# A change to a kernel

A Trainium2 kernel in raw Bass. Each change is traced through the code before it is run; then its result is given, and at the end why.

## The inputs

From the reference program:

~~~python
D_MODEL = 1024
BATCH = 1
SEQ = 256
DEPTH = 2
N_MEM = 256
ATT_GROUPS = ((128, 1), (512, 4), (2048, 16))
N_ATT_GROUPS = len(ATT_GROUPS)
ATT_HEADS = 4
ATT_HEAD_DIM = 128
ATT_WIDTH = ATT_HEADS * ATT_HEAD_DIM
Q_BLOCK = 128
HGRN_EXPAND = 128
HGRN_WIDTH = D_MODEL
HGRN_HEADS = HGRN_WIDTH // HGRN_EXPAND
HGRN_CHUNK = 64
D_FF = 2816
X_HEADS = 4
X_HEAD_DIM = D_MODEL // X_HEADS
ROPE_THETA = 10000.0
EPS = 1e-6
IN_SIZES = (N_ATT_GROUPS * ATT_WIDTH,) * 3 + (HGRN_WIDTH,) * 4 + (D_MODEL,) * 2
N_IN = sum(IN_SIZES)
HEAD_DIM = 64
D_MIX = D_MODEL
N_HEADS_A = 4
N_HEADS_B = 4
N_HEADS_C = D_MIX // HEAD_DIM - N_HEADS_A - N_HEADS_B
ROPE_DIM = HEAD_DIM // 4
ROPE_THETA_2 = 500000.0
MOBA_BLOCK = 256
MOBA_TOPK = 3
DSA_TOPK = 256
IDX_HEADS = 8
IDX_DIM = 64
N_MOD = 9
RMS_EPS = 1e-6
NEG = -1e30
D_IN = sum(SPLIT_SIZES)
_drawn_inputs = setup_inputs
def setup_inputs(seed=0):
    out = dict(first_inputs(seed))
    for name, value in second_inputs(seed + 1).items():
        if name != "x":
            out[name + "_2"] = value
    return out
def setup_inputs(seed=0):
    import zlib
    import numpy as np
    out = dict(_drawn_inputs(seed))
    spreads = {}
    factors = {'ffn1_norm': 3.086,
     'hgrn_head_norm': 4.608,
     'xattn_norm': 8.0,
     'mem_norm': 7.478,
     'ffn2_norm': 3.87,
     'qk_g_2': 8.0,
     'out_g_2': 4.01}
    for name, (base, spread) in spreads.items():
        noise = np.random.default_rng([zlib.crc32(name.encode()), seed]).standard_normal(out[name].shape)
        drawn = base * np.exp(spread * noise) if base else spread * noise
        out[name] = __import__('jax').numpy.asarray(drawn.astype(out[name].dtype))
    for name, factor in factors.items():
        out[name] = (out[name] * factor).astype(out[name].dtype)
    return out
~~~

## The kernel

This version passes the check below. Parts that the changes do not touch are left out, as marked.

~~~python
from contextlib import ExitStack
import numpy as np
import concourse.bass as bass
from concourse import mybir
F32 = mybir.dt.float32
F32R = mybir.dt.float32r
BF16 = mybir.dt.bfloat16
I32 = mybir.dt.int32
U8 = mybir.dt.uint8
ACT = mybir.ActivationFunctionType
ALU = mybir.AluOpType
AX = mybir.AxisListType
P = 128
T = 256
D = 1024
KD = D // P
DEPTH = 2
D_FF = 2816
CHUNKS = D_FF // T
EPS = 1e-6
GROUPS = ((128, 1), (512, 4), (2048, 16))
NG = len(GROUPS)
HEADS = 4
DH = 128
# ... lines 25 to 30 left out
TILE = 2048
FFN_TILES = 3 * CHUNKS
TWO_PI = 2 * np.pi
FFN_A = 0
MIX = FFN_A + FFN_TILES
# ... lines 36 to 42 left out
X_Q = M_KV1 + 6
X_O = X_Q + 4
FFN_B = X_O + 4
TILES_1 = FFN_B + FFN_TILES
HD = 64
HA, HB, HC = 4, 4, 8
# ... lines 49 to 68 stand in the diff
USES_2 = [(TILES_2 - j + RING - 1) // RING for j in range(RING)]
V1_FFN1, V1_MIX, V1_HEAD, V1_X, V1_MEM, V1_FFN2 = (KD * i for i in range(6))
V1_W = 6 * KD
V2_NORM, V2_OUT, V2_QK, V2_ADA = 0, 3 * KD, 4 * KD, 4 * KD + 4
V2_W = V2_ADA + 72
VEC_1 = 0
VEC_2 = VEC_1 + DEPTH * V1_W
VEC_LB = VEC_2 + DEPTH * V2_W
VEC_FIN = VEC_LB + DEPTH * KD
VEC_C = VEC_FIN + KD
VEC_INV = VEC_C + KD
VEC_W = VEC_INV + 1
# ... lines 81 to 90 left out
RUN = 64
class Chain:
    def __init__(self, eng, sem):
        self.eng, self.sem, self.n = eng, sem, 0
    def __call__(self, ins):
# ... lines 96 to 102 stand in the diff
        def sem(name):
            return ctx.enter_context(nc.semaphore(name))
        ring = sb("ring", [P, RING, TILE])
        x = sb("x", [P, KD, T])
        h = sb("h", [P, KD, T])
        mem = sb("mem", [P, KD, T])
        ffn_x_at = nc.sbuf_base
        qk = sb("qk", [P, 24, T])
        val = sb("val", [P, 2, NG * HEADS * DH])
        ffn_w_at = nc.sbuf_base
        hq = sb("hq", [P, KD, T])
        hk = sb("hk", [P, KD, T])
        hb = sb("hb", [P, KD, T])
        hi = sb("hi", [P, 2, D])
        a_hg = sb("a_hg", [P, HG, 3, P])
        att = sb("att", [P, HEADS, T])
        assert nc.sbuf_base - ffn_w_at == SPLITS * 2 * TILE * 4
        w_hi = nc.alloc_sbuf_tensor_at("w_hi", [P, SPLITS, TILE], F32R, offset=ffn_w_at)
        w_lo = nc.alloc_sbuf_tensor_at("w_lo", [P, SPLITS, TILE], F32R, offset=ffn_w_at + SPLITS * TILE * 4)
# ... lines 122 to 125 left out
        e_buf = [sb("e0", [P, KD, T]), sb("e1", [P, KD, T])]
        prob = [sb("prob0", [P, 9 * P]), sb("prob1", [P, 9 * P])]
        prob_t = sb("prob_t", [P, NG, 3 * P])
        con_sb = sb("con_sb", [P, C_W])
        vec_sb = sb("vec_sb", [P, VEC_W])
        lm = sb("lm", [P, LEVELS, P], U8)
        cos1 = sb("cos1", [P, T])
        sin1 = sb("sin1", [P, T])
        rope_a = sb("rope_a", [P, 2, T])
        rope_b = sb("rope_b", [P, 2, T])
# ... lines 136 to 142 stand in the diff
        small2 = sb("small2", [P, 2 * IDX])
        one = sb("one", [P, 1])
        eps = sb("eps", [P, 1])
        silu_c = sb("silu_c", [P, KD])
# ... lines 147 to 152 stand in the diff
        ident, ones = C(C_ID, P), C(C_ONE, P)
        loaded = [sem(f"slot_loaded{j}") for j in range(RING)]
        first = sem("tile_done")
        s = {"tile_done": first}
        for name in (
            "dve_chain", "act_chain", "pool_chain", "w_hi_ready", "w_lo_ready", "silu_done", "hidden_step", "prod_done", "x_ready", "sq_ready",
            "ss_ready", "var_ready", "rstd_ready", "h_ready", "evac_done", "forget_exp", "forget_ready", "log_ready",
            "cumsum_ready", "decay_arg", "decay_exp", "e_ready", "level_done", "level_used", "a_zeroed", "rot_done",
# ... lines 161 to 167 stand in the diff
            s[name] = sem(name)
        nums = [v.num for v in s.values()]
        layer_sems = range(min(nums), max(nums) + 1)
        S = type("S", (), s)
        def slot_wait(pe, l, block, p, m=0):
            j = p % RING
            if block == 1:
                before = l * (16 * USES_1[j]) + 16 * (p // RING + 1)
            else:
                before = l * (16 * USES_2[j]) + 16 * (DEPTH * USES_1[j] + p // RING + 1)
            pe.wait_ge(loaded[j], before + m * 16 if not isinstance(m, int) else before)
        def block_w(p, k, n):
            return ring[:, p % RING, k * T + n * P:k * T + (n + 1) * P]
        def project(pe, l, block, p, bank, src, m=0, start=True):
            slot_wait(pe, l, block, p, m)
            for n in range(2):
                for k in range(KD):
                    mm = nc.tensor.matmul(ps[:, bank, n * T:(n + 1) * T], block_w(p, k, n), src[:, k, :],
                                          start=(k == 0), stop=(k == KD - 1))
            mm.then_inc(S.tile_done, 1)
        def project_tok(pe, l, block, p, bank, src):
            slot_wait(pe, l, block, p)
# ... lines 190 to 194 left out
            mm.then_inc(S.tile_done, 1)
        def stream_in(sp, l, tiles, base, last_layer):
            full = tiles // RING
            with sp.Fori(1, full) as g:
                for j in range(RING):
                    sp.wait_ge(S.tile_done, g * RING + (j - RING + 1))
                    sp.dma_start(ring[:, j, :], tile_at(g * RING + l * tiles + (base + j))).then_inc(loaded[j], 16)
            for p in range(full * RING, tiles):
                sp.wait_ge(S.tile_done, p - RING + 1)
                sp.dma_start(ring[:, p % RING, :], tile_at(l * tiles + (base + p))).then_inc(loaded[p % RING], 16)
            def ahead(l):
                for j in range(RING):
                    last = (tiles - 1 - j) // RING * RING + j
                    sp.wait_ge(S.tile_done, last + 1)
                    sp.dma_start(ring[:, j, :], tile_at(l * tiles + (base + tiles + j))).then_inc(loaded[j], 16)
# ... lines 210 to 217 left out
        def norm_act(act, chain, n, x_count, sq, src=x, between=None):
            for half in range(2):
                if x_count:
                    act.wait_ge(S.x_ready, x_count)
# ... lines 222 to 228 left out
        def norm_pe(pe, n, sq):
# ... lines 230 to 233 left out
            mm.then_inc(S.ss_ready, 1)
# ... lines 235 to 238 left out
        def rstd_dve(dve, chain, n):
            dve.wait_ge(S.ss_ready, n + 1)
            nc.vector.tensor_scalar(var[:], ps[:, 0, 0:T], 1.0 / D, EPS, ALU.mult, ALU.add).then_inc(S.var_ready, 1)
            dve.wait_ge(S.rstd_ready, n + 1)
            refine(chain, rstd[:], var[:])
        def norm_dve(dve, chain, n, x_count, gain, shift=None, src=x, dst=h, split=False, stats=True, between=None):
            if x_count:
                dve.wait_ge(S.x_ready, x_count)
            for k in range(KD):
                ins = nc.vector.tensor_scalar(dst[:, k, :], src[:, k, :], gain[:, k:k + 1], None, ALU.mult)
            chain(ins)
            if between:
                between()
            if stats:
                rstd_dve(dve, chain, n)
            for half in range(2):
                part = dst[:, 4 * half:4 * half + 4, :]
                ins = nc.vector.tensor_tensor(part, part, rstd[:].unsqueeze(1).broadcast_to([P, 4, T]), ALU.mult)
                if shift is not None:
                    chain(ins)
                    for k in range(4 * half, 4 * half + 4):
                        ins = nc.vector.tensor_scalar(dst[:, k, :], dst[:, k, :], shift[:, k:k + 1], None, ALU.add)
                if split:
                    chain(ins)
                    hi_, lo = (b[:, 4 * half:4 * half + 4, :] for b in (h_hi, h_lo))
                    chain(nc.vector.tensor_copy(hi_, part))
                    ins = nc.vector.tensor_tensor(lo, part, hi_.bitcast(F32), ALU.subtract)
                ins.then_inc(S.h_ready, 1)
        def triple(out, hi_w, lo_w, hi_x, lo_x, start, stop, group=False):
# ... lines 268 to 271 left out
        def ffn_pe(pe, p0, f, n):
            def split_wait(t, m):
                pe.wait_ge(S.w_lo_ready, count(f, t, m))
            def gate_up(i, t, bank, m, inputs=None):
                for which, done in ((0, S.silu_done), (1, S.prod_done)):
                    pe.wait_ge(done, i + (CHUNKS * f + 1))
# ... lines 278 to 286 left out
                    mm.then_inc(S.tile_done, 1)
            def down(i, t, buf, m):
                pe.wait_ge(S.prod_done, i + (CHUNKS * f + 3))
                split_wait(t, m)
                for k in range(2):
                    for d in range(KD):
                        w = slice(k * D + d * P, k * D + (d + 1) * P)
# ... lines 294 to 296 left out
                mm.then_inc(S.tile_done, 1)
            for b in range(4):
                nc.tensor.matmul(ps[:, 4 + b, :], zeros[:, 0:P], zeros[:], start=True, stop=True)
            pe.wait_ge(S.h_ready, 2 * n + 1)
            gate_up(0, 0, 0, 0, inputs=2 * n + 2)
            with pe.Fori(0, CHUNKS // 2) as m:
                for b in range(2):
                    t = 2 + 3 * b
# ... lines 305 to 310 stand in the diff
        def done(p0, t, m):
            return p0 + t + 1 if isinstance(m, int) else m * RING + (p0 + t + 1)
        def first_high(act, l, block, p0, tiles=range(SPLITS)):
            for t in tiles:
                slot_wait(act, l, block, p0 + t)
                nc.scalar.activation(w_hi[:, t, :], ring[:, (p0 + t) % RING, :], ACT.Copy).then_inc(S.w_hi_ready, 1)
        def ffn_act(act, l, block, p0, f):
            def split(t, m):
                if isinstance(m, int) and t >= FFN_TILES:
                    return
                act.wait_ge(S.tile_done, done(p0, t - SPLITS, m))
                slot_wait(act, l, block, p0 + t, m)
                nc.scalar.activation(w_hi[:, t % SPLITS, :], ring[:, (p0 + t) % RING, :],
                                     ACT.Copy).then_inc(S.w_hi_ready, 1)
            def silu(t, b, m):
                act.wait_ge(S.tile_done, done(p0, t, m))
                nc.scalar.activation(g_buf[b], ps[:, b, :], ACT.Silu).then_inc(S.silu_done, 1)
# ... lines 328 to 351 left out
        def ffn_dve(dve, p0, f, split_before):
            def split(t, m):
                low_split(dve, p0, f, t, m)
            def gated(i, t, b, m):
                dve.wait_ge(S.silu_done, i + (CHUNKS * f + 3))
                dve.wait_ge(S.tile_done, done(p0, t, m))
# ... lines 358 to 383 left out
        def residual(dve, p_last, bank, scale):
            for b in range(4):
                dve.wait_ge(S.tile_done, p_last(b) + 1)
                if isinstance(scale, float):
                    part = x[:, 2 * b:2 * b + 2, :].rearrange("p k t -> p (k t)")
                    nc.vector.scalar_tensor_tensor(out=part, in0=ps[:, bank + b, :], scalar=scale, in1=part,
                                                   op0=ALU.mult, op1=ALU.add).then_inc(S.x_ready, 1)
                else:
# ... lines 392 to 395 left out
                    ins.then_inc(S.x_ready, 1)
        with nc.Block() as block:
            @block.sync
            def _(sp):
                sp.dma_start(con_sb[:], con[:, 0:C_W]).then_inc(S.load, 16)
                sp.dma_start(vec_sb[:], vec).then_inc(S.load, 16)
                sp.dma_start(pos_i[:], pos.broadcast_to([P, T])).then_inc(S.load, 16)
                sp.dma_start(e_buf[1][:].rearrange("p k t -> p (k t)")[:, 0:LEVELS * P], lmask).then_inc(S.load, 16)
                sp.dma_start(mem[:], mem_t.rearrange("(k p) t -> p k t", p=P)).then_inc(S.load, 16)
                sp.dma_start(x[:], x_t.rearrange("(k p) t -> p k t", p=P)).then_inc(S.load, 16)
                for j in range(RING):
                    sp.dma_start(ring[:, j, :], stream[j]).then_inc(loaded[j], 16)
                sp.wait_ge(S.load, 96)
            @block.gpsimd
            def _(pool):
                nc.gpsimd.memset(zeros[:], 0.0)
# ... lines 412 to 417 left out
            def _(act):
                chain = Chain(act, S.act_chain)
                act.wait_ge(S.load, 96)
                act.wait_ge(S.vec_ready, 1)
                norm_act(act, chain, 0, 0, e_buf[0], mem)
                act.wait_ge(S.decay_arg, 1)
                nc.scalar.activation(lb[:], lb[:], ACT.Exp).then_inc(S.decay_exp, 1)
# ... lines 425 to 430 stand in the diff
                dve.wait_ge(S.load, 96)
                nc.vector.tensor_copy(lm[:].rearrange("p a b -> p (a b)"),
                                      e_buf[1][:].rearrange("p k t -> p (k t)")[:, 0:LEVELS * P])
                rstd_dve(dve, chain, 0)
                nc.vector.tensor_tensor(mem[:], mem[:], rstd[:].unsqueeze(1).broadcast_to([P, KD, T]), ALU.mult)
                lbv = vec_sb[:, VEC_LB:VEC_LB + DEPTH * KD].rearrange("p (l k) -> p l k", l=DEPTH)
                top = small[:, 0:KD]
                chain(nc.vector.tensor_tensor(top, lbv[:, 0, :], lbv[:, 1, :], ALU.max))
                nc.vector.tensor_tensor(lb[:], lbv, top.unsqueeze(1).broadcast_to([P, DEPTH, KD]),
                                        ALU.subtract).then_inc(S.decay_arg, 1)
                dve.wait_ge(S.decay_exp, 1)
                chain(nc.vector.tensor_tensor(top, lb[:, 0, :], lb[:, 1, :], ALU.add))
                chain(nc.vector.reciprocal(top, top))
                chain(nc.vector.tensor_tensor(lb[:], lb[:], top.unsqueeze(1).broadcast_to([P, DEPTH, KD]), ALU.mult))
                chain(nc.vector.tensor_tensor(lb[:, 1, :], lb[:, 0, :], lb[:, 1, :], ALU.add))
# ... lines 446 to 454 left out
                for table, quarter in ((sin1, 0.0), (cos1, 0.25)):
# ... lines 456 to 458 left out
                    chain(nc.vector.scalar_tensor_tensor(out=table[:], in0=turn, scalar=-c1, in1=ang,
                                                         op0=ALU.mult, op1=ALU.add))
                    for c in (c2, c3):
                        chain(nc.vector.scalar_tensor_tensor(out=table[:], in0=turn, scalar=-c, in1=table[:],
                                                             op0=ALU.mult, op1=ALU.add))
                    chain(nc.vector.tensor_scalar(table[:], table[:], quarter * TWO_PI, None, ALU.add))
                    pi = float(np.nextafter(np.float32(np.pi), np.float32(0)))
# ... lines 466 to 473 left out
            v = buf[:].rearrange("p k (g two c) -> p (k g) two c", two=2, c=half)
            return v[:, :, 0, :], v[:, :, 1, :]
# ... lines 476 to 483 stand in the diff
                if n >= 3:
                    pe.wait_ge(S.evac_done, n - 2)
# ... lines 486 to 590 left out
            pe.wait_ge(S.o_ready, 1)
# ... lines 592 to 600 left out
            for j in range(2):
                p = M_YA + j
                slot_wait(pe, l, 1, p)
# ... lines 604 to 608 left out
                mm.then_inc(S.tile_done, 1)
# ... lines 610 to 622 left out
            pe.wait_ge(S.x_ready, 8)
# ... lines 624 to 649 left out
            def x_weigh(hd):
                pe.wait_ge(S.pt_ready, HEADS + hd + 1)
                pt = prob_t[:].rearrange("p a b -> p (a b)")
                for dt in range(2):
                    for kt in range(2):
                        c = hd * XHD + dt * P
                        mm = nc.tensor.matmul(ps[:, hd, dt * T:(dt + 1) * T], val[:, kt, c:c + P],
# ... lines 657 to 666 left out
            pe.wait_ge(S.att_ready, 2 * HEADS)
            for b in range(4):
                project(pe, l, 1, X_O + b, 4 + b, e_buf[1])
# ... lines 670 to 681 stand in the diff
                src = ps[:, bank, :]
                if len(out.shape) == 3:
                    src = src.rearrange("p (a t) -> p a t", a=2)
                nc.scalar.activation(out, src, func, scale=scale).then_inc(S.evac_done, 1)
# ... lines 686 to 696 left out
            for i in range(LEVELS + 1):
                for n in (2 * i, 2 * i + 1):
                    dst = qk[:, 2 * n:2 * n + 2, :] if n < 12 else val[:, :, (n - 12) * T:(n - 11) * T]
# ... lines 700 to 790 left out
        def one_dve(dve, l):
            chain = Chain(dve, S.dve_chain)
            dve.sem_inc(S.prod_done, 2)
            chain(nc.vector.tensor_copy(v_now[:, 0:V1_W], vec_sb[:, bass.ds(l * V1_W + VEC_1, V1_W)]))
            chain(nc.vector.tensor_copy(lb_now[:, 1, :], lb[:].rearrange("p l k -> p (l k)")[:, bass.ds(l * KD, KD)]))
            nc.vector.tensor_scalar(lb_now[:, 0, :], lb_now[:, 1, :], -1.0, 1.0, ALU.mult, ALU.add)
            nc.vector.memset(small[:, 15:16], 0.0).then_inc(S.vec_ready, 1)
            norm_dve(dve, chain, 0, 0, v_now[:, V1_FFN1:V1_FFN1 + KD], split=True,
                     between=lambda: first_low(dve, FFN_A, 0, (0,)))
# ... lines 800 to 805 stand in the diff
            for hd in range(HG):
                ins = nc.vector.tensor_scalar(hk[:, hd, :], hk[:, hd, :], lb_now[:, 0, hd:hd + 1],
                                              lb_now[:, 1, hd:hd + 1], ALU.mult, ALU.add)
            chain(ins)
            nc.vector.tensor_scalar(hb[:], hk[:], 2.0 ** -64, None, ALU.max).then_inc(S.forget_ready, 1)
            chain(nc.vector.tensor_scalar(hk[:], hk[:], -1.0, 1.0, ALU.mult, ALU.add))
# ... lines 812 to 815 left out
            nc.vector.tensor_tensor_scan(b_flat, keep, b_flat, 0.0, ALU.mult, ALU.add).then_inc(S.cumsum_ready, 1)
            dve.wait_ge(S.cumsum_ready, 1)
            def args(i):
# ... lines 819 to 825 left out
                if half == 2 * RUN:
                    e = e_buf[i % 2][:].rearrange("p k (c n) -> p k c n", n=RUN)
                    b = hb[:].rearrange("p k (c n) -> p k c n", n=RUN)
                    end = [b[:, :, c, RUN - 1:RUN].broadcast_to([P, KD, RUN]) for c in range(3)]
# ... lines 830 to 833 left out
                    nc.vector.tensor_tensor(e[:, :, 0, :], e[:, :, 0, :], end[1], ALU.add).then_inc(S.decay_arg, 1)
# ... lines 835 to 849 left out
            def gather(i):
                if i == 0:
                    dve.wait_ge(S.a_zeroed, 1)
                for g in range(2):
# ... lines 854 to 857 left out
                    else:
                        src = ps[:, 4 + 2 * g:6 + 2 * g, :].rearrange("p b (a two t) -> p (b a) two t", a=2, two=2)
# ... lines 860 to 884 left out
            nc.vector.tensor_scalar(hq_flat, ps[:, 4:8, :].rearrange("p b t -> p (b t)"), 1.0 / P, EPS,
                                    ALU.mult, ALU.add).then_inc(S.o_var, 1)
# ... lines 887 to 895 left out
            ins.then_inc(S.o_ready, 1)
# ... lines 897 to 926 left out
            for hd in range(HEADS):
                parts = ((ps[:, 4, 0:3 * P], 0, 3 * P),
# ... lines 929 to 934 left out
            for b in range(4):
                dve.wait_ge(S.tile_done, M_YB + b + 1)
                part = e_buf[0][:, 2 * b:2 * b + 2, :].rearrange("p k t -> p (k t)")
                nc.vector.scalar_tensor_tensor(out=part, in0=part, scalar=1.0, in1=ps[:, 4 + b, :],
                                               op0=ALU.add, op1=ALU.mult).then_inc(S.yb_used, 1)
            dve.wait_ge(S.yb_used, 4)
            for j in range(2):
                dve.wait_ge(S.tile_done, M_YA + j + 1)
                part = e_buf[1][:, 4 * j:4 * j + 4, :].rearrange("p k t -> p (k t)")
                nc.vector.scalar_tensor_tensor(out=part, in0=part, scalar=1.0,
                                               in1=ps[:, 2 * j:2 * j + 2, :].rearrange("p b t -> p (b t)"),
                                               op0=ALU.add, op1=ALU.mult).then_inc(S.ya_used, 1)
                dve.wait_ge(S.ya_used, j + 1)
                nc.vector.tensor_tensor(part, part, e_buf[0][:, 4 * j:4 * j + 4, :].rearrange("p k t -> p (k t)"),
                                        ALU.add).then_inc(S.merged, 1)
            residual(dve, lambda b: M_OUT + b, 0, 0.5)
            norm_dve(dve, chain, 2, 8, v_now[:, V1_X:V1_X + KD])
# ... lines 952 to 963 left out
            first_low(dve, FFN_B, 1, range(SPLITS))
            residual(dve, lambda b: X_O + b, 4, 1.0)
# ... lines 966 to 972 stand in the diff
                part = qk[:, 2 * n:2 * n + 2, :]
                pool.wait_ge(S.evac_done, 12 + n + 1)
                if n >= 1:
                    pool.wait_ge(S.rope_done, n)
                nc.gpsimd.tensor_tensor(rope_a[:], part, cos1[:].unsqueeze(1).broadcast_to([P, 2, T]),
# ... lines 978 to 980 left out
                nc.gpsimd.tensor_tensor(part, rope_a[:], rope_b[:], ALU.add).then_inc(S.rope_done, 1)
            pool.wait_ge(S.scores_done, HEADS)
            pool.wait_ge(S.vec_ready, 1)
            for k in range(KD):
# ... lines 985 to 990 stand in the diff
                def _(sp):
                    stream_in(sp, l, TILES_1, 0, False)
# ... lines 993 to 1005 left out
        with nc.Block() as block:
            @block.sync
            def _(sp):
                sp.dma_start(con_sb[:, C_OWN:C_W], con[:, C_OWN + C_NEXT:C_W + C_NEXT]).then_inc(S.load, 16)
                sp.wait_ge(S.load, 16)
            @block.tensor
            def _(pe):
# ... lines 1013 to 1019 stand in the diff
                rstd_dve(dve, Chain(dve, S.dve_chain), 0)
                for k in range(KD):
                    nc.vector.scalar_tensor_tensor(out=x[:, k, :], in0=x[:, k, :],
                                                   scalar=vec_sb[:, VEC_FIN + k:VEC_FIN + k + 1], in1=rstd[:],
# ... lines 1024 to 1032 left out
        m8 = hb[:].rearrange("p k t -> p (k t)")[:, 6 * P:6 * P + 16]
        relu = e_buf[0][:].rearrange("p k t -> p (k t)").rearrange("p (u n) -> p u n", u=4)
        st = a_hg[:].rearrange("p a b c -> p (a b c)").rearrange("p (u n) -> p u n", u=8)
# ... lines 1036 to 1060 stand in the diff
            def tile(n):
                p = Z_QI + n
                if n >= 3:
                    pe.wait_ge(S.evac_done, n - 2)
                if n == 2:
                    slot_wait(pe, l, 2, p)
# ... lines 1067 to 1075 left out
                    mm.then_inc(S.tile_done, 1)
# ... lines 1077 to 1080 left out
            def head_sums(j):
                pe.wait_ge(S.head_sq, j - NORMED + 1)
                pe.wait_ge(S.rot_scaled, j)
                nc.tensor.matmul(ps[:, 3, :], C(C_BD, P),
                                 e_buf[1][:, 2 * (j - NORMED):2 * (j - NORMED) + 2, :].rearrange("p k t -> p (k t)"),
                                 start=True, stop=True).then_inc(S.head_ss, 1)
            def rotate(j):
                at, n = ropes[j]
                if j >= NORMED:
                    pe.wait_ge(S.head_ready, j - NORMED + 1)
# ... lines 1091 to 1109 left out
            for u, (qt, heads) in enumerate(units):
                pe.wait_ge(S.ki_ready, 1)
# ... lines 1112 to 1147 left out
            def sums(c):
# ... lines 1149 to 1154 left out
                nc.tensor.matmul(ps[:, 2, P:T], ones, ll[:, T:3 * P], start=False, stop=True,
# ... lines 1156 to 1158 left out
            def weigh(n, w, v, bank, ready, used, done):
# ... lines 1160 to 1163 left out
                nc.tensor.matmul(ps[r, bank, 0:T], val[:, 0, v:v + HD], w[:, 0:T], start=True, stop=False,
                                 skip_group_check=True)
                nc.tensor.matmul(ps[r, bank, P:T], val[:, 1, v:v + HD], w[:, T:3 * P], start=False, stop=True,
                                 skip_group_check=True).then_inc(done, 1)
            for n in range(HEADS_2 + 1):
# ... lines 1169 to 1176 stand in the diff
                    sums(i)
                    weigh(i, pt2[:, i % 2, :], i * HD, 7, S.pt_ready, S.att_ready, S.pv_done)
                    weigh(i, st[:, 6 + i % 2, :], (HEADS_2 + i) * HD, 3, S.a_ready, S.o_copied, S.o_done)
            for b in range(4):
# ... lines 1181 to 1183 left out
                    pe.wait_ge(S.pt_ready, HEADS_2)
                mm = nc.tensor.matmul(ps[:, 4 + b, :], C(C_BD, P),
                                      e_buf[0][:, 2 * b:2 * b + 2, :].rearrange("p k t -> p (k t)"),
# ... lines 1187 to 1201 stand in the diff
                    pe.wait_ge(S.sq_ready, 5 + k // 4 + 1)
                mm = nc.tensor.matmul(ps[:, 0, 0:T], ones, e_buf[0][:, k, :], start=(k == 0), stop=(k == KD - 1))
            mm.then_inc(S.ss_ready, 1)
        def two_act(act, l):
            chain = Chain(act, S.act_chain)
            act.sem_inc(S.silu_done, 2)
# ... lines 1208 to 1213 stand in the diff
                act.wait_ge(S.tile_done, p + 1)
                src = ps[:, n % 3, :].rearrange("p (a t) -> p a t", a=2)
                if n == 2:
                    nc.scalar.activation(fq[0:HD, 4, :], ps[0:HD, 2, 0:T], ACT.Copy)
                    nc.scalar.activation(w_idx[:], ps[:, 2, T:T + 2 * IDX], ACT.Copy).then_inc(S.evac_done, 1)
                elif n < 2:
                    nc.scalar.activation(fq[:, 2 * n:2 * n + 2, :], src, ACT.Copy).then_inc(S.evac_done, 1)
                elif n < 7:
# ... lines 1222 to 1224 left out
                    nc.scalar.activation(e_buf[1][:, 2 * (n - 3):2 * (n - 3) + 2, :], src,
                                         ACT.Square).then_inc(S.head_sq, 1)
                    nc.scalar.activation(fq[:, at:at + 2, :], src, ACT.Copy).then_inc(S.evac_done, 1)
                elif n < 11:
                    nc.scalar.activation(val[:, :, (n - 7) * T:(n - 6) * T], src, ACT.Copy).then_inc(S.evac_done, 1)
                else:
                    at = 13 + 2 * (n - 11)
                    nc.scalar.activation(fq[:, at:at + 2, :], src, ACT.Copy).then_inc(S.evac_done, 1)
            def head_rstd(j):
                i = j - NORMED
                act.wait_ge(S.head_var, i + 1)
                part = e_buf[1][:, 2 * i:2 * i + 2, :]
                chain(nc.scalar.activation(part, e_buf[0][:, 2 * i:2 * i + 2, :], ACT.Ln))
                nc.scalar.activation(part, part, ACT.Exp, scale=-0.5).then_inc(S.head_rs, 1)
# ... lines 1239 to 1241 left out
            nc.scalar.activation(fq[HD:P, 4, :], fq[0:HD, 4, :], ACT.Copy).then_inc(S.ki_ready, 1)
# ... lines 1243 to 1245 left out
            act.wait_ge(S.head_ready, N_ROPE - NORMED)
# ... lines 1247 to 1296 left out
        def two_dve(dve, l):
            chain = Chain(dve, S.dve_chain)
            dve.sem_inc(S.prod_done, 2)
            chain(nc.vector.tensor_copy(v_now[:], vec_sb[:, bass.ds(l * V2_W + VEC_2, V2_W)]))
# ... lines 1301 to 1326 stand in the diff
                if j >= NORMED:
                    i = j - NORMED
                    vv, rr = (e[:, 2 * i:2 * i + 2, :].rearrange("p k t -> p (k t)") for e in e_buf)
                    dve.wait_ge(S.head_ss, i + 1)
                    nc.vector.tensor_scalar(vv, ps[:, 3, :], 1.0 / HD, EPS, ALU.mult, ALU.add).then_inc(S.head_var, 1)
                    dve.wait_ge(S.head_rs, i + 1)
# ... lines 1333 to 1336 left out
                    nc.vector.scalar_tensor_tensor(out=part, in0=part, scalar=v_now[:, g:g + 1],
                                                   in1=e_buf[1][:, 2 * i:2 * i + 2, :].rearrange("p k t -> p (k t)"),
                                                   op0=ALU.mult, op1=ALU.mult).then_inc(S.head_ready, 1)
# ... lines 1340 to 1348 left out
            for u, (qt, heads) in enumerate(units):
                dve.wait_ge(S.relu_ready, u + 1)
                part = score[:, 0:P] if qt == 0 else score[:, P:3 * P]
                for i, j in enumerate(heads):
                    w = w_idx[:, qt * IDX + j:qt * IDX + j + 1]
                    src = relu[:, u % 4, unit_cols(qt, i)]
# ... lines 1355 to 1378 left out
            def soften(n):
# ... lines 1380 to 1384 left out
                nc.vector.scalar_tensor_tensor(out=p[:, 0:3 * P], in0=ps[:, 4 + n % 2, 0:3 * P], scalar=HD ** -0.5,
                                               in1=mask, op0=ALU.mult, op1=ALU.add).then_inc(S.scores_read, 1)
# ... lines 1387 to 1397 left out
            for n in range(HEADS_2 + 1):
                if n < HEADS_2:
                    soften(n)
                    dve.wait_ge(S.z_done, n + 1)
                    nc.vector.scalar_tensor_tensor(out=st[:, n % 2, :], in0=ps[:, n % 2, 0:3 * P], scalar=HD ** -0.5,
                                                   in1=C(C_M3, 3 * P), op0=ALU.mult,
                                                   op1=ALU.add).then_inc(S.zm_ready, 1)
# ... lines 1405 to 1408 left out
                    nc.vector.scalar_tensor_tensor(out=st[:, 4 + n % 2, :], in0=st[:, n % 2, :], scalar=0.0,
                                                   in1=st[:, 2 + n % 2, :], op0=ALU.max,
                                                   op1=ALU.add).then_inc(S.l_ready, 1)
# ... lines 1412 to 1420 left out
            nc.vector.tensor_scalar(vv, ps[:, 4:8, :].rearrange("p b t -> p (b t)"), 1.0 / HD, EPS,
                                    ALU.mult, ALU.add).then_inc(S.o_var, 1)
            dve.wait_ge(S.o_rstd, 1)
            refine(chain, rr, vv)
            for k in range(KD):
                ins = nc.vector.scalar_tensor_tensor(out=hk[:, k, :], in0=hk[:, k, :],
# ... lines 1427 to 1443 stand in the diff
                if j >= NORMED:
                    pool.wait_ge(S.head_ready, j - NORMED + 1)
# ... lines 1446 to 1449 left out
                nc.gpsimd.tensor_tensor(rope_a[0:r, 0:n, :], part,
                                        con_sb[0:r, C_COS:C_COS + T].unsqueeze(1).broadcast_to([r, n, T]),
                                        ALU.mult).then_inc(S.pool_chain, 1)
                pool.wait_ge(S.pool_chain, j + 1)
# ... lines 1454 to 1459 stand in the diff
                def _(sp):
                    stream_in(sp, l, TILES_2, DEPTH * TILES_1, True)
# ... lines 1462 to 1524 left out
def by_columns(w):
    n = w.shape[1] // T
    return w.reshape(KD, P, n, T).transpose(2, 1, 0, 3).reshape(n, P, TILE)
def by_ffn(gate, up, down):
    g, u = by_columns(gate), by_columns(up)
    d = down.reshape(CHUNKS, 2, P, D).transpose(0, 2, 1, 3).reshape(CHUNKS, P, TILE)
    tiles = [g[0], u[0]]
    for i in range(1, CHUNKS):
        tiles += [g[i], u[i], d[i - 1]]
    return tiles + [d[CHUNKS - 1]]
def layer_one(a, l):
# ... lines 1536 to 1540 left out
    tiles = by_ffn(gu[:, :D_FF], gu[:, D_FF:], a["ffn1_w_down"][l])
    for part in (fb, qb, ib, q, k, v, og, ga, gb, a["w_hgrn_branch"][l]):
        tiles += list(by_columns(part))
    tiles += list(a["w_att_branch"][l].reshape(HEADS, P, 2, 512).transpose(2, 1, 0, 3).reshape(2, P, TILE))
    kv = list(by_columns(a["xattn_wkv"][l]))
    tiles += kv[:2] + list(by_columns(a["w_mix_out"][l])) + kv[2:]
    tiles += list(by_columns(a["xattn_wq"][l])) + list(by_columns(a["xattn_wo"][l]))
    gu = a["ffn2_w_gu"][l]
    tiles += by_ffn(gu[:, :D_FF], gu[:, D_FF:], a["ffn2_w_down"][l])
    assert len(tiles) == TILES_1
    return tiles
def layer_two(a, l):
# ... lines 1553 to 1555 left out
    part, at = {}, 0
    for name, size in zip(names, sizes):
        part[name] = w[:, at:at + size]
# ... lines 1559 to 1572 stand in the diff
def vectors(a):
    cols = []
    for l in range(DEPTH):
        cols += [columns(a[n][l]) for n in ("ffn1_norm", "mix_norm", "hgrn_head_norm", "xattn_norm", "mem_norm",
                                            "ffn2_norm")]
    for l in range(DEPTH):
        cols += [columns(a["norm_g_2"][l]).reshape(P, 3 * KD), columns(a["out_g_2"][l])]
        cols += [np.concatenate([a["qk_g_2"][l].T] * 2, axis=0)]
        cols += [columns(a["b_ada_2"][l])]
    cols += [columns(a["hgrn_lower_bounds"]).reshape(P, DEPTH * KD), columns(a["final_norm"])]
    cols += [columns(a["c_2"][0])]
    inv = np.float32(10000.0) ** (-np.arange(0, DH, 2, dtype=np.float32) / np.float32(DH))
    cols += [np.concatenate([inv, inv]).astype(np.float32)[:, None]]
    out = np.concatenate(cols, axis=1)
    assert out.shape[1] == VEC_W
    return np.ascontiguousarray(out)
def kernel(**inputs):
    import concourse.bacc as bacc
    from concourse.bass_utils import run_bass_kernel_spmd as run
    a = {k: np.asarray(v) for k, v in inputs.items()}
    tiles = []
    for l in range(DEPTH):
        tiles += layer_one(a, l)
# ... lines 1596 to 1604 stand in the diff
    args = [nc.dram_tensor(n, v.shape, mybir.dt.from_np(v.dtype), kind="ExternalInput").ap()
            for n, v in arrays.items()]
    args.append(nc.dram_tensor("out_t", (D, T), F32, kind="ExternalOutput").ap())
    program(nc, *args)
    r = run(nc, [arrays], core_ids=[0])
    return np.ascontiguousarray(r.results[0]["out_t"].T)[None]
~~~

## The check

Each version is built for the chip and then run in the instruction-level simulator with its race detector on. The run must end, and the outputs must be finite and agree with the reference within bounds. A version can fail by a data race, a semaphore race, a deadlock, NaN or inf, wrong values, a read of memory that it has not written, or a refusal by the build. The simulator fills memory that was never written with NaN and refuses most reads of bytes that still belong to an earlier tile.

## Change 1, to the kernel above

~~~diff
--- before.py
+++ after.py
@@ -49,20 +49,18 @@
 IDX = 8
 ROPE_DIM = 16
 TOPK = min(256, T // 4)
-ADA = 0
-N_FRONT = KD
-N_MID = 3 * KD // 2
-N_LATE = 2 * KD
-FFN_C = ADA + N_FRONT
-ADA_MID = FFN_C + FFN_TILES
-Z_QI = ADA_MID + N_MID
+ADA_TILES = 9 * D // T
+PER_FFN = CHUNKS
+ADA_SLOTS = 4 * DEPTH * PER_FFN
+MODS = 9 * KD
+FFN_C = 0
+Z_QI = FFN_C + FFN_TILES
 Z_KI = Z_QI + 2
 Z_B = Z_KI + 1
 Z_A = Z_B + 2
 Z_V = Z_A + 2
 Z_C = Z_V + 4
-Z_LATE = Z_C + 4
-Z_O = Z_LATE + N_LATE
+Z_O = Z_C + 4
 FFN_D = Z_O + 4
 TILES_2 = FFN_D + FFN_TILES
 USES_1 = [(TILES_1 - j + RING - 1) // RING for j in range(RING)]
@@ -96,7 +94,7 @@
         self.n += 1
         ins.then_inc(self.sem, 1)
         self.eng.wait_ge(self.sem, self.n)
-def program(nc, x_t, mem_t, pos, stream, vec, con, lmask, out):
+def program(nc, x_t, mem_t, pos, stream, ada, vec, con, lmask, out):
     with ExitStack() as ctx:
         def sb(name, shape, dt=F32):
             return ctx.enter_context(nc.sbuf_tensor(name, shape, dt))
@@ -136,7 +134,8 @@
         rstd = sb("rstd", [P, T])
         var = sb("var", [P, T])
         v_now = sb("v_now", [P, V2_W])
-        mod = sb("mod", [P, 72])
+        mod = sb("mod", [P, MODS])
+        mod_sum = sb("mod_sum", [P, 2 * ADA_SLOTS])
         lb = sb("lb", [P, DEPTH, KD])
         lb_now = sb("lb_now", [P, 2, KD])
         small = sb("small", [P, 16])
@@ -147,6 +146,7 @@
         zeros = sb("zeros", [P, 512], BF16)
         pos_i = sb("pos_i", [P, T], I32)
         g_buf = [prob[0][:, 0:512], prob[1][:, 0:512]]
+        ada_acc = val[:].rearrange("p a v -> p (a v)")[:, 0:PER_FFN * T].rearrange("p (u n) -> p u n", n=T)
         ps = ctx.enter_context(nc.psum_tensor("ps", [P, 8, 512], F32))
         def C(at, n):
             return con_sb[:, at:at + n]
@@ -161,7 +161,7 @@
             "rot_scaled", "rope_done", "o_done", "o_copied", "o_ss", "o_var", "o_rstd", "o_ready", "scores_done",
             "scores_read", "max_ready", "exp_ready", "probs_ready", "pt_done", "pt_ready", "pv_done",
             "att_ready", "yb_used", "ya_used", "merged", "mem_ready", "store", "load", "vec_ready",
-            "ada_done", "mod_ready", "head_sq", "head_ss", "head_var", "head_rs", "head_ready", "ki_ready",
+            "ada_loaded0", "ada_loaded1", "ada_step", "ada_done", "ada_summed", "mod_ready", "head_sq", "head_ss", "head_var", "head_rs", "head_ready", "ki_ready",
             "logit_done", "relu_ready", "relu_used", "mask_ready", "z_done", "zm_ready", "soft_ready",
             "l_ready", "cum_done", "arg_ready", "a_ready", "wi_ready", "last",
         ):
@@ -305,6 +305,42 @@
                     gate_up(2 * m + (1 + b), t, (1 + b) % 2, m)
                     down(2 * m + b, t + 2, b, m)
             down(CHUNKS - 1, FFN_TILES - 1, (CHUNKS - 1) % 2, 0)
+        def ada_pool(pool, l, first, done, step, free):
+            def load(i):
+                pool.dma_start(e_buf[(i + 1) % 2][:].rearrange("p k t -> p (k t)"),
+                               ada[bass.ds(l * (2 * PER_FFN) + (first + i), 1)].rearrange("o p n -> p (o n)")
+                               ).then_inc((S.ada_loaded0, S.ada_loaded1)[(i + done) % 2], 16)
+            def product(i):
+                w = e_buf[(i + 1) % 2]
+                pool.wait_ge((S.ada_loaded0, S.ada_loaded1)[(i + done) % 2], 16 * ((done + i) // 2 + 1))
+                at = step + 3 * i
+                nc.gpsimd.tensor_tensor(w[:], w[:], silu_c[:].unsqueeze(2).broadcast_to([P, KD, T]),
+                                        ALU.mult).then_inc(S.ada_step, 1)
+                pool.wait_ge(S.ada_step, at + 1)
+                nc.gpsimd.tensor_tensor(w[:, 0:4, :], w[:, 0:4, :], w[:, 4:8, :], ALU.add).then_inc(S.ada_step, 1)
+                pool.wait_ge(S.ada_step, at + 2)
+                nc.gpsimd.tensor_tensor(w[:, 0:2, :], w[:, 0:2, :], w[:, 2:4, :], ALU.add).then_inc(S.ada_step, 1)
+                pool.wait_ge(S.ada_step, at + 3)
+                nc.gpsimd.tensor_tensor(ada_acc[:, i, :], w[:, 0, :], w[:, 1, :], ALU.add).then_inc(S.ada_done, 1)
+            for i in range(2):
+                free(i)
+                load(i)
+            for i in range(PER_FFN):
+                product(i)
+                if i + 2 < PER_FFN:
+                    pool.wait_ge(S.ada_done, done + i + 1)
+                    load(i + 2)
+        def ada_pe(pe, done):
+            pe.wait_ge(S.ada_done, done + PER_FFN)
+            for i in range(PER_FFN):
+                for n in range(2):
+                    mm = nc.tensor.matmul(ps[:, 1, 2 * i + n:2 * i + n + 1], ada_acc[:, i, n * P:(n + 1) * P],
+                                          ones[:, 0:1], start=True, stop=True)
+            mm.then_inc(S.ada_summed, 1)
+        def ada_dve(dve, l, chain, first, n):
+            dve.wait_ge(S.ada_summed, n)
+            chain(nc.vector.tensor_copy(mod_sum[:, bass.ds(l * (4 * PER_FFN) + 2 * first, 2 * PER_FFN)],
+                                        ps[:, 1, 0:2 * PER_FFN]))
         def count(f, t, m):
             c = FFN_TILES * f + t + 1
             return c if isinstance(m, int) else m * RING + c
@@ -425,6 +461,7 @@
                 act.wait_ge(S.rot_scaled, 1)
                 nc.scalar.activation(sin1[:], sin1[:], ACT.Sin)
                 nc.scalar.activation(cos1[:], cos1[:], ACT.Sin)
+                nc.scalar.activation(silu_c[:], vec_sb[:, VEC_C:VEC_C + KD], ACT.Silu)
             @block.vector
             def _(dve):
                 chain = Chain(dve, S.dve_chain)
@@ -476,8 +513,8 @@
         def one_pe(pe, l):
             norm_pe(pe, 0, e_buf[0])
             ffn_pe(pe, FFN_A, 0, 0)
-            norm_wait = 4
-            pe.wait_ge(S.x_ready, norm_wait)
+            ada_pe(pe, 0)
+            pe.wait_ge(S.x_ready, 4)
             norm_pe(pe, 1, e_buf[0])
             pe.wait_ge(S.h_ready, 4)
             for n in range(12):
@@ -670,12 +707,14 @@
             pe.wait_ge(S.x_ready, 12)
             norm_pe(pe, 3, e_buf[0])
             ffn_pe(pe, FFN_B, 1, 3)
+            ada_pe(pe, PER_FFN)
         def one_act(act, l):
             chain = Chain(act, S.act_chain)
             act.sem_inc(S.silu_done, 2)
             norm_act(act, chain, 0, 0, e_buf[0], between=lambda: first_high(act, l, 1, FFN_A, (0,)))
             first_high(act, l, 1, FFN_A, range(1, SPLITS))
             ffn_act(act, l, 1, FFN_A, 0)
+            act.wait_ge(S.ada_done, PER_FFN)
             norm_act(act, chain, 1, 4, e_buf[0])
             def evac(p, out, bank, func=ACT.Copy, scale=1.0):
                 act.wait_ge(S.tile_done, p + 1)
@@ -800,6 +839,7 @@
             ffn_dve(dve, FFN_A, 0, 1)
             residual(dve, lambda b: FFN_A + FFN_TILES - 1, 4, 0.5)
             norm_dve(dve, chain, 1, 4, v_now[:, V1_MIX:V1_MIX + KD])
+            ada_dve(dve, l, chain, 0, 1)
             dve.wait_ge(S.evac_done, 4)
             chain(nc.vector.tensor_scalar(hk[:], hk[:], 1.0, None, ALU.add))
             chain(nc.vector.reciprocal(hk[:], hk[:]))
@@ -966,7 +1006,14 @@
             norm_dve(dve, chain, 3, 12, v_now[:, V1_FFN2:V1_FFN2 + KD], split=True)
             ffn_dve(dve, FFN_B, 1, SPLITS)
             residual(dve, lambda b: FFN_B + FFN_TILES - 1, 4, 0.5)
+            ada_dve(dve, l, chain, PER_FFN, 2)
         def one_pool(pool, l):
+            def free_a(i):
+                if i == 1:
+                    pool.wait_ge(S.ss_ready, 1)
+            def free_b(i):
+                pool.wait_ge(S.tile_done, X_O + 4) if i == 0 else pool.wait_ge(S.ss_ready, 4)
+            ada_pool(pool, l, 0, 0, 0, free_a)
             pool.wait_ge(S.x_ready, 4)
             nc.gpsimd.memset(a_hg[:], 0.0).then_inc(S.a_zeroed, 1)
             for n in range(12):
@@ -985,6 +1032,7 @@
                 ins = nc.gpsimd.tensor_scalar(qk[:, 16 + k, :], mem[:, k, :], v_now[:, V1_MEM + k:V1_MEM + k + 1],
                                               1.0, ALU.mult, ALU.mult)
             ins.then_inc(S.mem_ready, 1)
+            ada_pool(pool, l, PER_FFN, PER_FFN, 3 * PER_FFN, free_b)
         with nc.Fori(0, DEPTH) as l:
             with nc.Block() as block:
                 @block.sync
@@ -1013,7 +1061,6 @@
                 norm_pe(pe, 0, e_buf[0])
             @block.scalar
             def _(act):
-                nc.scalar.activation(silu_c[:], vec_sb[:, VEC_C:VEC_C + KD], ACT.Silu)
                 norm_act(act, Chain(act, S.act_chain), 0, 0, e_buf[0])
             @block.vector
             def _(dve):
@@ -1036,25 +1083,13 @@
         pt2 = prob_t
         units = [(0, (0, 2, 4, 6)), (0, (1, 3, 5, 7))] + [(1, hs) for hs in ((0, 2), (1, 3), (4, 6), (5, 7))]
         HEADS_2 = HA + HB
-        LATE_AT = 3 * P
         def unit_cols(qt, i):
             n = P * (qt + 1)
             return slice(i * n, (i + 1) * n)
-        def modulation(pe, l, p0, tiles, bank, at):
-            for j in tiles:
-                slot_wait(pe, l, 2, p0 + j)
-                for n in range(2):
-                    c = at + 2 * j + n
-                    for k in range(KD):
-                        mm = nc.tensor.matmul(ps[:, bank, c:c + 1], block_w(p0 + j, k, n), silu_c[:, k:k + 1],
-                                              start=(k == 0), stop=(k == KD - 1))
-                mm.then_inc(S.tile_done, 1)
         def two_pe(pe, l):
             norm_pe(pe, 0, e_buf[0])
-            modulation(pe, l, ADA, range(N_FRONT), 3, 0)
             ffn_pe(pe, FFN_C, 0, 0)
-            modulation(pe, l, ADA_MID, range(KD // 2), 1, 0)
-            modulation(pe, l, ADA_MID, range(KD // 2, N_MID), 3, 0)
+            ada_pe(pe, 0)
             pe.wait_ge(S.x_ready, 4)
             norm_pe(pe, 1, e_buf[0])
             pe.wait_ge(S.h_ready, 4)
@@ -1169,8 +1204,6 @@
                 if n < HEADS_2:
                     scores(n)
                     sticks(n)
-                if n == 0:
-                    modulation(pe, l, Z_LATE, range(N_LATE // 2), 2, LATE_AT)
                 if n >= 1:
                     i = n - 1
                     flip(i)
@@ -1187,15 +1220,13 @@
                                       start=True, stop=True)
             mm.then_inc(S.o_ss, 1)
             pe.wait_ge(S.arg_ready, HEADS_2)
-            modulation(pe, l, Z_LATE, range(N_LATE // 2, N_LATE), 2, LATE_AT)
             pe.wait_ge(S.o_ready, 1)
             for b in range(4):
-                if b == 2:
-                    pe.wait_ge(S.mod_ready, 1)
                 project(pe, l, 2, Z_O + b, b, hk)
             pe.wait_ge(S.x_ready, 8)
             norm_pe2(pe)
             ffn_pe(pe, FFN_D, 1, 2)
+            ada_pe(pe, PER_FFN)
         def norm_pe2(pe):
             for k in range(KD):
                 if k % 4 == 0:
@@ -1208,6 +1239,7 @@
             norm_act(act, chain, 0, 0, e_buf[0])
             first_high(act, l, 2, FFN_C)
             ffn_act(act, l, 2, FFN_C, 0)
+            act.wait_ge(S.ada_done, PER_FFN)
             norm_act(act, chain, 1, 4, e_buf[0])
             def evac(n):
                 p = Z_QI + n
@@ -1301,26 +1333,31 @@
             rstd_dve(dve, chain, 0)
             first_low(dve, FFN_C, 0, (0,))
             parts = [mod[:, i * KD:(i + 1) * KD] for i in range(9)]
-            def add_bias(group, end, src):
+            def add_bias(group, end):
                 to = slice(group * KD, end * KD)
-                chain(nc.vector.tensor_tensor(mod[:, to], src, v_now[:, V2_ADA + to.start:V2_ADA + to.stop], ALU.add))
+                chain(nc.vector.tensor_tensor(mod[:, to], mod_sum[:, bass.ds(l * MODS + to.start, to.stop - to.start)],
+                                              v_now[:, V2_ADA + to.start:V2_ADA + to.stop], ALU.add))
+            def ada_dve_two(first, n):
+                dve.wait_ge(S.ada_summed, n)
+                chain(nc.vector.tensor_copy(
+                    mod_sum[:, bass.ds(l * (4 * PER_FFN) + (4 * DEPTH * PER_FFN + 2 * first), 2 * PER_FFN)],
+                    ps[:, 1, 0:2 * PER_FFN]))
             def gain(i):
                 chain(nc.vector.scalar_tensor_tensor(out=parts[3 * i + 1], in0=parts[3 * i + 1], scalar=1.0,
                                                      in1=v_now[:, V2_NORM + i * KD:V2_NORM + (i + 1) * KD],
                                                      op0=ALU.add, op1=ALU.mult))
-            dve.wait_ge(S.tile_done, ADA + N_FRONT)
-            add_bias(0, 2, ps[:, 3, 0:2 * KD])
+            add_bias(0, 5)
             gain(0)
+            gain(1)
+            chain(nc.vector.tensor_scalar(parts[2], parts[2], 0.5, None, ALU.mult))
             norm_dve(dve, chain, 0, 0, parts[1], parts[0], split=True, stats=False)
             ffn_dve(dve, FFN_C, 0, 1)
-            dve.wait_ge(S.tile_done, ADA_MID + KD // 2)
-            add_bias(2, 3, ps[:, 1, 0:KD])
-            chain(nc.vector.tensor_scalar(parts[2], parts[2], 0.5, None, ALU.mult))
             residual(dve, lambda b: FFN_C + FFN_TILES - 1, 4, parts[2])
-            dve.wait_ge(S.tile_done, ADA_MID + N_MID)
-            add_bias(3, 5, ps[:, 3, KD:3 * KD])
-            gain(1)
             norm_dve(dve, chain, 1, 4, parts[4], parts[3])
+            ada_dve_two(0, 1)
+            add_bias(5, 9)
+            gain(2)
+            chain(nc.vector.tensor_scalar(parts[8], parts[8], 0.5, None, ALU.mult))
             def rope(j):
                 at, n = ropes[j]
                 r = HD if n == 1 else P
@@ -1427,17 +1464,19 @@
                                                      scalar=v_now[:, V2_OUT + k:V2_OUT + k + 1],
                                                      in1=e_buf[1][:, k, :], op0=ALU.mult, op1=ALU.mult)
             ins.then_inc(S.o_ready, 1)
-            dve.wait_ge(S.tile_done, Z_LATE + N_LATE)
-            add_bias(5, 9, ps[:, 2, LATE_AT:LATE_AT + 2 * N_LATE])
-            dve.sem_inc(S.mod_ready, 1)
-            gain(2)
-            chain(nc.vector.tensor_scalar(parts[8], parts[8], 0.5, None, ALU.mult))
             first_low(dve, FFN_D, 1, (0,))
             residual(dve, lambda b: Z_O + b, 0, parts[5])
             norm_dve(dve, chain, 2, 8, parts[7], parts[6], split=True)
             ffn_dve(dve, FFN_D, 1, 1)
             residual(dve, lambda b: FFN_D + FFN_TILES - 1, 4, parts[8])
+            ada_dve_two(PER_FFN, 2)
         def two_pool(pool, l):
+            def free_c(i):
+                if i == 1:
+                    pool.wait_ge(S.ss_ready, 1)
+            def free_d(i):
+                pool.wait_ge(S.o_ready, 1) if i == 0 else pool.wait_ge(S.ss_ready, 3)
+            ada_pool(pool, l, 2 * DEPTH * PER_FFN, 0, 0, free_c)
             for j, (at, n) in enumerate(ropes):
                 r = HD if n == 1 else P
                 part = fq[0:r, at:at + n, :]
@@ -1454,6 +1493,7 @@
                 pool.wait_ge(S.rot_scaled, j + 1)
                 nc.gpsimd.tensor_tensor(part, rope_a[0:r, 0:n, :], rope_b[0:r, 0:n, :],
                                         ALU.add).then_inc(S.rope_done, 1)
+            ada_pool(pool, l, 2 * DEPTH * PER_FFN + PER_FFN, PER_FFN, 3 * PER_FFN, free_d)
         with nc.Fori(0, DEPTH) as l:
             with nc.Block() as block:
                 @block.sync
@@ -1559,14 +1599,11 @@
         at += size
     ki = np.zeros((D, T), w.dtype)
     ki[:, :HD], ki[:, HD:HD + IDX] = part["ki"], part["wi"]
-    ada = list(by_columns(a["w_ada_2"][l]))
-    tiles = ada[:N_FRONT]
-    tiles += by_ffn(a["ffn_w1_2"][l, 0], a["ffn_w3_2"][l, 0], a["ffn_w2_2"][l, 0])
-    tiles += ada[N_FRONT:N_FRONT + N_MID]
+    tiles = by_ffn(a["ffn_w1_2"][l, 0], a["ffn_w3_2"][l, 0], a["ffn_w2_2"][l, 0])
     for w_ in (part["qi"], ki, part["qb"], part["kb"], part["qa"], part["ka"], part["va"], part["vb"],
                part["vc"], part["qc"], part["kc"]):
         tiles += list(by_columns(w_))
-    tiles += ada[N_FRONT + N_MID:] + list(by_columns(a["w_out_2"][l]))
+    tiles += list(by_columns(a["w_out_2"][l]))
     tiles += by_ffn(a["ffn_w1_2"][l, 1], a["ffn_w3_2"][l, 1], a["ffn_w2_2"][l, 1])
     assert len(tiles) == TILES_2
     return tiles
@@ -1596,9 +1633,12 @@
     for l in range(DEPTH):
         tiles += layer_two(a, l)
     con, lm = constants()
+    mods = np.zeros((ADA_SLOTS, P, TILE), np.float32)
+    for l in range(DEPTH):
+        mods[l * ADA_TILES:(l + 1) * ADA_TILES] = by_columns(a["w_ada_2"][l])
     arrays = {
         "x_t": np.ascontiguousarray(a["x"][0].T), "mem_t": np.ascontiguousarray(a["mem"][0].T),
-        "pos": np.ascontiguousarray(a["positions"]), "stream": np.stack(tiles), "vec": vectors(a),
+        "pos": np.ascontiguousarray(a["positions"]), "stream": np.stack(tiles), "ada": mods, "vec": vectors(a),
         "con": con, "lmask": lm,
     }
     nc = bacc.Bacc("TRN2", target_bir_lowering=False, num_devices=1)
~~~

### Trace

1. The hunks, in order.
 - Constants: the ADA tiles leave the layer-two stream. PER_FFN = CHUNKS = 11, ADA_SLOTS = 88, MODS = 72, FFN_C = 0.
 - Signature: a DRAM operand `ada`. SBUF: `mod_sum` [P, 176], and `ada_acc` as a view of `val`. Semaphores: ada_loaded0/1, ada_step and ada_summed added.
 - New helpers: `ada_pool` (DMA and products in e_buf[1]/e_buf[0], sums into val), `ada_pe` (PSUM bank 1, columns 0..21), `ada_dve` (bank 1 to mod_sum).
 - Preamble ACT: `silu_c` moves here from the middle block.
 - one_pe, one_act, one_dve, one_pool: a call after each FFN, an ACT wait on ada_done, and two Pool passes.
 - Middle block: silu_c removed.
 - two_pe: every `modulation` removed, with the `mod_ready` wait; two `ada_pe` calls added. two_act gets a wait.
 - two_dve: biases read mod_sum; `ada_dve_two` comes after norm 1 and at the end.
 - two_pool: two passes.
 - Host: layer_two tile list and the `mods` array.

2. Slots and coverage. Block one covers `l*22 + first + i`: 0..21 at l=0 and 22..43 at l=1. Block two has first = 44 or 55: 44..65, then 66..87. All are below 88. `mods` fills 0..71 with two sets of 36 tiles and leaves zeros after. In mod_sum, slot q owns columns 2q and 2q+1. Block one writes `l*44 + 2*first`, block two adds 88; the last write covers 154..175 of 176.

3. Is a sum read before it exists? At l=0, columns 0..71 come from slots 0..35, all done in block one. At l=1, `add_bias(0, 5)` reads columns 72..111, slots 36..55. Slots 44..65 were done in block two, l=0. `add_bias(5, 9)` reads 112..143, slots 56..71; slots 66..71 are copied by `ada_dve_two(0, 1)` just before it. Closed.

4. Arithmetic. `by_columns` gives tile[p, k*256+t] = w[k*128+p, n*256+t]. The product with silu_c[p,k] folds 8 to 4 to 2 to 1 over k. The matmul with lhsT `ada_acc[:, i, n*P:(n+1)*P]` and `ones[:, 0:1]` sums over p into column 2i+n. This equals the old product. `start=True` on each column clears only bits, and nothing accumulates later, so columns already written keep their data.

5. DMA semaphores. Pass one, done=0: i=0,2,..,10 use ada_loaded0 and wait 16..96; i=1,..,9 use ada_loaded1 and wait 16..80. Pass two, done=11: i=0 uses ada_loaded1 and waits 16*(11//2+1)=96, its sixth load. i=1 uses ada_loaded0 and waits 112, its seventh. i=10 waits 176 on ada_loaded1, its eleventh. Each semaphore has one load in flight, because load(i+2) follows `pool.wait_ge(S.ada_done, done + i + 1)`. Closed.

6. Pool chain. ada_step waits are at+1, at+2, at+3 with at = 3i, and 33+3i in pass two. Each later instruction reads what the waited one wrote. Operands are SBUF only, legal for Pool under the Trainium skill's PSUM page.

7. e_buf reuse. Pass one loads e_buf[1] at the block start, and e_buf[0] after `ss_ready` 1, when PE has read the squares. ACT overwrites e_buf[0] for norm 1 only after `act.wait_ge(S.ada_done, PER_FFN)`. Block one's pass two takes e_buf[1] after `tile_done` X_O+4, when the last projection of e_buf[1] has finished, and e_buf[0] after `ss_ready` 4. Block two's pass two uses `o_ready` 1, raised by DVE's last read of e_buf[1], then `ss_ready` 3, raised by norm_pe2. Closed on the printed accesses.

8. val reuse. The first evacuation into val waits for a projection issued on PE after `ada_pe`; the Trainium skill's tensor engine page states that matmuls complete in program order. x_weigh's reads of val precede the X_O projections. Whether the FFN aliases at `ffn_x_at` reach val stands in omitted lines 122 to 125. Only 704 bytes of mod_sum are added; the SBUF total cannot be formed from the printed sizes.

9. Is bank 1 free when `ada_pe` writes it? The last down waits `prod_done` 10+3 = 13: the seed 2 plus 11 products. Chunk 9 in bank 1 was read earlier by ACT. The write itself is ordered.

10. Who next writes bank 1, against DVE's copy out of it? In block two PE runs:
 `ada_pe(pe, 0)`, `pe.wait_ge(S.x_ready, 4)`, `norm_pe(pe, 1, e_buf[0])`, `pe.wait_ge(S.h_ready, 4)`, then the tiles.
 DVE runs `residual(...)`, `norm_dve(dve, chain, 1, 4, parts[4], parts[3])`, then `ada_dve_two(0, 1)`, whose copy reads `ps[:, 1, 0:2 * PER_FFN]`.
 The increment of h_ready to 4 is attached inside norm_dve, before the copy is issued.

11. First trips of the tile loop. ACT evacuates `ps[:, n % 3, :]`, so tile 0 is in bank 0, tile 1 in bank 1 and tile 2 in bank 2. The evac guard is `if n >= 3: pe.wait_ge(S.evac_done, n - 2)`; n=1 does not meet it. A weight-slot wait concerns only DMA and PE's own tile_done. After h_ready 4, PE may therefore write bank 1 over all 512 columns while the copy has not read columns 0..21. No printed wait makes PE follow that copy.

12. Does something else close it? `dve.wait_ge(S.ada_summed, n)` orders PE's sums before the copy, not the copy before PE's next write. The copy's own increment goes to dve_chain, on which only DVE waits. `ss_ready` and `x_ready` both precede it. evac_done 1 is first needed after tile 1, and that comes from ACT. The removed code read bank 1 (`add_bias(2, 3, ps[:, 1, 0:KD])`) before residual, whose x_ready increments PE waited on, and bank 3 before norm_dve. The new order loses that edge. Tile 0's sixteen matmuls probably give the copy time to finish, so values may come out right, but time is not an ordering. The Trainium skill's PSUM page has an unsynchronised TensorE write and VectorE read in one bank and quadrant as a collision.

13. Block one has the same shape: `norm_dve(... 1, 4 ...)` then `ada_dve(dve, l, chain, 0, 1)`, with PE released by `pe.wait_ge(S.h_ready, 4)` into projections guarded only from n=3. Their bank argument is in omitted lines; block two's banks are printed. The two calls at block ends have no later PE write in their block.

14. Remaining places. tile_done stays consistent: the modulation tiles left both the stream and PE, and FFN_C, Z_O and TILES_2 are shifted together. `mod_ready` loses both increment and wait. `silu_c` is written in the preamble after `load` 96, before any Pool read. No wait cycle appears: beyond Pool's own loads, steps and earlier waits, ada_done depends only on ss_ready, tile_done and o_ready values raised earlier.

15. Weighing. Indices, sums, loads and e_buf reuse hold. The fault is the bank 1 copy placed after the h_ready release, against PE's tile 1, unordered on every schedule. The forecast is that the race detector reports a PSUM access pair that nothing orders. The residual doubt is the omitted lines of the tile loop.

Verdict before the run: it fails with a data race (chance of passing: 12 in 100).

### Result

The version failed with a data race.

~~~text
PsumBankConflict: PSUM bank conflict (core 0): PE WRITE(ps) and the earlier DVE READ(ps) both use PSUM bank 1, partitions 0-31, and nothing orders them: the earlier instruction is DVE instruction #140 and engine PE is only synchronized with DVE instructions through #139.
Prior Instruction I-3688 : DVE TensorCopy out=[dt.float32@mod_sum_set:R[DVE_tmp_3693][[176, 128], [1, 22]]] in=[dt.float32@ps_set+512:[[4096, 128], [1, 22]]]  update:S[dve_chain]++1
Current Instruction I-908 :  PE Matmult wait:S[slot_loaded4]>=R[PE_tmp_888] out=[dt.float32@ps_set+512:[[4096, 128], [1, 256]]] in=[dt.float32@h_set:[[2048, 128], [1, 256]], dt.float32@ring_set+8192:[[12288, 128], [1, 128]]] start_tensor_calc=True stop_tensor_calc=False tile_size=(128, 128) tile_position=(0, 0) 
~~~

## Trying a fix

Steps 10 to 13 found it. DVE #140 is the TensorCopy from ps_set+512 into mod_sum; the bank 1 Matmult knows DVE only through #139, norm 1's last h_ready increment. The copy must precede norm_dve in both blocks, so that h_ready 4 covers it.

~~~diff
--- before.py
+++ after.py
@@ -839,6 +839,6 @@
             ffn_dve(dve, FFN_A, 0, 1)
             residual(dve, lambda b: FFN_A + FFN_TILES - 1, 4, 0.5)
+            ada_dve(dve, l, chain, 0, 1)
             norm_dve(dve, chain, 1, 4, v_now[:, V1_MIX:V1_MIX + KD])
-            ada_dve(dve, l, chain, 0, 1)
             dve.wait_ge(S.evac_done, 4)
             chain(nc.vector.tensor_scalar(hk[:], hk[:], 1.0, None, ALU.add))
@@ -1354,6 +1354,6 @@
             ffn_dve(dve, FFN_C, 0, 1)
             residual(dve, lambda b: FFN_C + FFN_TILES - 1, 4, parts[2])
+            ada_dve_two(0, 1)
             norm_dve(dve, chain, 1, 4, parts[4], parts[3])
-            ada_dve_two(0, 1)
             add_bias(5, 9)
             gain(2)
~~~

The chain wait completes each copy before norm 1 can raise h_ready, and PE waits for h_ready 4 before its tiles. The earlier ada_summed wait makes no cycle: PE raises it before its x_ready wait, and Pool's first pass needs only ss_ready 1. Counts and space stay the same. The remaining risk is a second fault hidden by the first, in the later Pool passes or left-out aliases. Chance of passing: 82 in 100.

The patched version failed with a semaphore race.

~~~text
SemaphoreRace: Pool (I-4630) drains, which waits for semaphore $157 ada_loaded0 to reach 352, the software DGE's count for the DMAs it queued on it, but the semaphore is at 176 after being decremented or cleared without a dma_reset: on hardware Pool is still waiting (dma_reset the semaphore before clearing it).
~~~

### A second try, on top of the first

The bank conflict is gone, and a second fault that it hid now shows. Both ada_loaded semaphores stand in S, so layer_sems covers them; left-out lines likely clear that range between layers. In each block and layer ada_pool issues 22 Pool DMAs, eleven per semaphore, or 176. The software DGE keeps counting and expects 352 after two rounds, while ada_loaded0, once cleared, reaches 176 again. The change's new names in S set this off. A repair has to let both counts grow through the kernel. Allocated beside loaded, before tile_done, they fall outside layer_sems. Each product wait then needs l times 176 more, and 352 more in block two, whose first is 44 or 55. This keeps the loads on Pool and needs no edit of left-out clearing code.

~~~diff
--- before.py
+++ after.py
@@ -153,4 +153,5 @@
         ident, ones = C(C_ID, P), C(C_ONE, P)
         loaded = [sem(f"slot_loaded{j}") for j in range(RING)]
+        ada_loaded = [sem(f"ada_loaded{j}") for j in range(2)]
         first = sem("tile_done")
         s = {"tile_done": first}
@@ -162,5 +163,5 @@
             "scores_read", "max_ready", "exp_ready", "probs_ready", "pt_done", "pt_ready", "pv_done",
             "att_ready", "yb_used", "ya_used", "merged", "mem_ready", "store", "load", "vec_ready",
-            "ada_loaded0", "ada_loaded1", "ada_step", "ada_done", "ada_summed", "mod_ready", "head_sq", "head_ss", "head_var", "head_rs", "head_ready", "ki_ready",
+            "ada_step", "ada_done", "ada_summed", "mod_ready", "head_sq", "head_ss", "head_var", "head_rs", "head_ready", "ki_ready",
             "logit_done", "relu_ready", "relu_used", "mask_ready", "z_done", "zm_ready", "soft_ready",
             "l_ready", "cum_done", "arg_ready", "a_ready", "wi_ready", "last",
@@ -307,11 +308,13 @@
             down(CHUNKS - 1, FFN_TILES - 1, (CHUNKS - 1) % 2, 0)
         def ada_pool(pool, l, first, done, step, free):
+            earlier = 16 * PER_FFN * DEPTH * (first // (2 * DEPTH * PER_FFN))
             def load(i):
                 pool.dma_start(e_buf[(i + 1) % 2][:].rearrange("p k t -> p (k t)"),
                                ada[bass.ds(l * (2 * PER_FFN) + (first + i), 1)].rearrange("o p n -> p (o n)")
-                               ).then_inc((S.ada_loaded0, S.ada_loaded1)[(i + done) % 2], 16)
+                               ).then_inc(ada_loaded[(i + done) % 2], 16)
             def product(i):
                 w = e_buf[(i + 1) % 2]
-                pool.wait_ge((S.ada_loaded0, S.ada_loaded1)[(i + done) % 2], 16 * ((done + i) // 2 + 1))
+                pool.wait_ge(ada_loaded[(i + done) % 2],
+                             l * (16 * PER_FFN) + (earlier + 16 * ((done + i) // 2 + 1)))
                 at = step + 3 * i
                 nc.gpsimd.tensor_tensor(w[:], w[:], silu_c[:].unsqueeze(2).broadcast_to([P, KD, T]),
~~~

Each semaphore gains exactly 176 per block and layer, so the waits start from bases 0, 176, 352 and 528, and the last count is 704, as the software DGE counts it. Each still has one load in flight, and the semaphore total is unchanged. The register-valued waits follow the form of slot_wait. The remaining risks are left-out lines that clear more than layer_sems, and another fault beyond the second layer's first block. Chance of passing: 80 in 100.

The patched version passed the check.

The pass confirms both patches together, and it bears out the guess, marked likely, that left-out lines clear `layer_sems`; the patched version was not run on a chip. Both faults are cured. DVE now waits for Pool's sums before norm 1's gain multiplies, an overlap given up. "The copy must precede norm_dve" is too strong: it need only complete before the `h_ready` increment to 4, near that function's end. "A repair has to let both counts grow through the kernel" is too strong as well: the message itself names another repair, a `dma_reset` of the semaphore before it is cleared.

## Why change 1 failed

The first rule is that two engines which use one PSUM bank and quadrant need an ordering. It is in the first message and on the Trainium skill's PSUM page. Before the change, the reads of banks 1 and 3 came before `residual` or `norm_dve`, whose increments PE awaited.

The second rule comes from the second message: the software DGE keeps its own count for a semaphore on which it has queued DMAs, so clearing that semaphore without a `dma_reset` and then queueing further DMAs on it leaves Pool's drain waiting. Before the change the modulation tiles arrived through `sp.dma_start` on `loaded`, which is allocated before `tile_done` and so lies outside `layer_sems`.

On the PSUM page, an overlap on a chip raises `PSUM_COLLISION` and spoils the read. The code permits it; whether the timing meets is not run.

The trace in hindsight. Steps 10 to 12 hold and decided the first fault. They proved the race in block two; the reported pair is likely the twin that step 13 named in block one, which runs first and whose bank rested on left-out lines. The patched version has neither. Step 5's counts hold within one block and layer, but it closed the DMA semaphores without asking what clears them between rounds, and the second run failed there. Step 15 is false for the same reason where it says that the loads hold, and it names the bank 1 copy as the only fault. Step 8 rested on left-out lines for the FFN aliases and on an SBUF total that could not be formed; the patched version passed with both as they were.

To carry over. When a PSUM evacuation is added or moved on one engine, check that it completes before the increment that releases the next writer of that bank; an increment issued ahead of the copy does not cover it. When DMAs are added on Pool's queue, check also whether anything clears their semaphore without a `dma_reset` while the software DGE still counts on it.
